# A change to a kernel

A Trainium2 kernel in Tile. Each change is traced through the code before it is run; then its result is given, and at the end why.

## The inputs

From the reference program:

~~~python
D_MODEL = 4096
BATCH = 1
SEQ = 256
DEPTH = 1
MIX_WIDTH = D_MODEL
ML_HEADS = 8
ML_DV = MIX_WIDTH // 2 // ML_HEADS
ML_DQK = ML_DV // 2
ML_WIDTH = ML_HEADS * ML_DV
ML_QK_WIDTH = ML_HEADS * ML_DQK
ML_CHUNK = 64
ML_CONV = 4
NSA_HEADS = 16
NSA_HD = (MIX_WIDTH - ML_WIDTH) // NSA_HEADS
NSA_GROUPS = 4
NSA_HPG = NSA_HEADS // NSA_GROUPS
NSA_WIDTH = NSA_HEADS * NSA_HD
NSA_KV_WIDTH = NSA_GROUPS * NSA_HD
CMP_STRIDE = 16
CMP_LEN = 2 * CMP_STRIDE
CMP_HIDDEN = 2 * NSA_HD
SEL_LEN = 64
SEL_TOPK = 16
SEL_QBLOCK = 64
WIN = 512
WIN_QBLOCK = 128
N_BRANCH = 3
REL_BUCKETS = 32
REL_MAX_DIST = 128
PLE_DIM = 256
EPS = 1e-6
NEG_INF = -1e30
FORCE_SCORE = 1e4
IN_SPLITS = (ML_QK_WIDTH, ML_QK_WIDTH, ML_WIDTH, ML_WIDTH, ML_WIDTH, ML_HEADS, ML_HEADS,
             NSA_WIDTH, NSA_KV_WIDTH, NSA_KV_WIDTH, NSA_KV_WIDTH, NSA_KV_WIDTH,
             NSA_KV_WIDTH, NSA_KV_WIDTH, NSA_HEADS * N_BRANCH, NSA_WIDTH)
IN_WIDTH = sum(IN_SPLITS)
_drawn_inputs = setup_inputs
def setup_inputs(seed: int = 0) -> dict:
    key = jax.random.key(seed)
    ks = jax.random.split(key, 20)
    L = DEPTH
    def nrm(k, shape, s):
        return s * jax.random.normal(k, shape, jnp.float32)
    return {
        'x': nrm(ks[0], (BATCH, SEQ, D_MODEL), 1.0),
        'p': nrm(ks[1], (DEPTH, BATCH, SEQ, PLE_DIM), 1.0),
        'norm_w': 1.0 + nrm(ks[2], (L, D_MODEL), 0.05),
        'w_in': nrm(ks[3], (L, D_MODEL, IN_WIDTH), D_MODEL ** -0.5),
        'ml_conv_w': nrm(ks[4], (L, ML_CONV, 2 * ML_QK_WIDTH), ML_CONV ** -0.5),
        'ml_i_bias': nrm(ks[5], (L, ML_HEADS), 0.1),
        'ml_f_bias': 3.0 + nrm(ks[6], (L, ML_HEADS), 0.5),
        'ml_head_norm_w': 1.0 + nrm(ks[7], (L, ML_HEADS, ML_DV), 0.05),
        'nsa_q_norm_w': 1.0 + nrm(ks[8], (L, NSA_HD), 0.05),
        'nsa_k_norm_w': 1.0 + nrm(ks[9], (L, N_BRANCH, NSA_HD), 0.05),
        'cmp_pe_k': nrm(ks[10], (L, CMP_LEN, NSA_HD), 0.1),
        'cmp_pe_v': nrm(ks[11], (L, CMP_LEN, NSA_HD), 0.1),
        'cmp_k_w1': nrm(ks[12], (L, CMP_LEN * NSA_HD, CMP_HIDDEN), (CMP_LEN * NSA_HD) ** -0.5),
        'cmp_k_w2': nrm(ks[13], (L, CMP_HIDDEN, NSA_HD), CMP_HIDDEN ** -0.5),
        'cmp_v_w1': nrm(ks[14], (L, CMP_LEN * NSA_HD, CMP_HIDDEN), (CMP_LEN * NSA_HD) ** -0.5),
        'cmp_v_w2': nrm(ks[15], (L, CMP_HIDDEN, NSA_HD), CMP_HIDDEN ** -0.5),
        'rel_bias': nrm(ks[16], (REL_BUCKETS, NSA_HEADS), 0.5),
        'w_out': nrm(ks[17], (L, MIX_WIDTH, D_MODEL), MIX_WIDTH ** -0.5),
        'ple_proj': nrm(ks[18], (L, PLE_DIM, D_MODEL), PLE_DIM ** -0.5),
        'ple_gate': nrm(ks[19], (L, D_MODEL, D_MODEL), D_MODEL ** -0.5),
    }
def setup_inputs(seed=0):
    import zlib
    import numpy as np
    out = dict(_drawn_inputs(seed))
    spreads = {}
    factors = {'ml_i_bias': 64.0,
     'ml_head_norm_w': 5.669,
     'nsa_q_norm_w': 8.0,
     'nsa_k_norm_w': 8.0,
     'cmp_pe_k': 8.0,
     'cmp_pe_v': 5.381,
     'rel_bias': 6.063}
    for name, (base, spread) in spreads.items():
        noise = np.random.default_rng([zlib.crc32(name.encode()), seed]).standard_normal(out[name].shape)
        drawn = base * np.exp(spread * noise) if base else spread * noise
        out[name] = __import__('jax').numpy.asarray(drawn.astype(out[name].dtype))
    for name, factor in factors.items():
        out[name] = (out[name] * factor).astype(out[name].dtype)
    return out
~~~

## The kernel

This version passes the check below. Parts that the changes do not touch are left out, as marked.

~~~python
from collections import deque
from contextlib import ExitStack
import numpy as np
import concourse.bass as bass
import concourse.tile as tile
from concourse import mybir
from concourse._compat import with_exitstack
from concourse.masks import make_identity
F32 = mybir.dt.float32
F32R = mybir.dt.float32r
AF = mybir.ActivationFunctionType
OP = mybir.AluOpType
# ... lines 13 to 27 left out
SINGLES = ["nq0", "nq1", "nq2", "nq3", "mq0", "mk0", "mq1", "mk1"]
P1, P2, P3, P4, P5 = range(-11, -6)
# ... lines 30 to 33 left out
def _plan(head, mixed, between, tail):
    p = [("C", k) for k in head]
    for m, k in zip(mixed, between):
        ms = m if isinstance(m, tuple) else (m,)
        p += [("a", x) for x in ms] + [("C", k)] + [("c", x) for x in ms]
    return p + [("C", k) for k in tail]
PROJ = [("p", 0), ("p", 1)]
# ... lines 41 to 50 stand in the diff
PLANS[1] = _plan((0,), (9, 11, 13, 3, 5, 7, 1), (2, 4, 6, 8, 10, 12, 14), (15,))
HOMES = {
    "u": {9: ("nat2", 0), 11: ("nat2", 1), 13: ("nat3", 0), 7: ("nat3", 1), 3: ("a", 0), 5: ("a", 1), 1: ("qt", None)},
    "w": {9: ("nat1", 0), 11: ("nat1", 1), 3: ("b", 0), 5: ("b", 1), 13: ("a", 0), 7: ("a", 1)},
    "x": {9: ("sq", None), 11: ("pt", None), 3: ("qt", None), 5: ("qt", None), 1: ("b", 0)},
    "y": {3: ("qt", None), 5: ("qt", None), 7: ("sq", None), 13: ("pt", None), 9: ("b", 0), 11: ("b", 1), 1: ("a", 0)},
# ... lines 57 to 64 stand in the diff
    def __init__(self, n):
        self.n, self.i, self.t = n, 0, None
@with_exitstack
def hymba_block(ctx: ExitStack, tc: tile.TileContext, a, out: bass.AP):
    nc = tc.nc
    MM = nc.tensor.matmul
    cp = ctx.enter_context(tc.tile_pool(name="consts", bufs=1))
    sm_ = ctx.enter_context(tc.tile_pool(name="smalls", bufs=1))
    wk = ctx.enter_context(tc.tile_pool(name="work", bufs=1))
    psp = ctx.enter_context(tc.tile_pool(name="psum", bufs=1, space=bass.MemoryType.PSUM))
    drp = ctx.enter_context(tc.tile_pool(name="dram", bufs=1, space=bass.MemoryType.DRAM))
    ctx.enter_context(tc.manual_schedule())
    def bank(bset, i, shape):
        if bset:
            return side(i, shape)
        return psp.tile(shape, F32, tag=f"mm{i // 2}", name=f"mm{i // 2}", bufs=2)
    def side(i, shape):
        return psp.tile(shape, F32, tag=f"sd{i}", name=f"sd{i}")
    def utile(shape):
        return wk.tile(shape, F32, tag="u", name="u", bufs=3)
# ... lines 85 to 90 left out
    def small(shape, tag, bufs=2):
        return sm_.tile(shape, F32, tag=tag, name=tag, bufs=bufs)
    later = deque()
    def const(name, shape):
        t = cp.tile(shape, F32, name=name + "_c")
        later.append(lambda: nc.sync.dma_start(t, a[name]))
# ... lines 97 to 100 left out
    warm = utile([128, 512])
    nc.vector.memset(warm, 0.0)
    nc.scalar.activation(warm[:, 0:1], warm[:, 1:2], AF.Copy)
# ... lines 104 to 116 left out
    later.append(lambda: nc.sync.dma_start(rel33[0:32, :], a["rel"]))
# ... lines 118 to 125 left out
    later.append(lambda: nc.sync.dma_start(w2, a["w2"]))
    rt = cp.tile([128, 2], F32, name="rt")
# ... lines 128 to 134 left out
    mrow = cp.tile([8, 256], F32, name="mrow")
    gt = cp.tile([128, 3, 8], F32, name="gt")
    em = cp.tile([128, 2, 8], F32, name="em")
    hss = cp.tile([128, 2, 8], F32, name="hss")
# ... lines 139 to 144 stand in the diff
    done = set()
    def step(queues=None):
        for queue in queues or (urgent, fifo):
            while queue:
                try:
                    next(queue[0])
                    return True
                except StopIteration:
                    queue.popleft()
        return False
    def step_dry(gens=dry):
        for g in list(gens):
# ... lines 157 to 159 left out
            elif got == "wait":
# ... lines 161 to 163 left out
    def require(flag):
        n = 0
        while flag not in done:
            n += 1
            assert (step() or step_dry() or step_dry(sums_of_c)) and n < 10000, flag
    def rsqrt(dst, src, n):
        nc.scalar.activation(dst, src, AF.Sqrt, scale=1.0 / n, bias=epst[0:dst.shape[0]])
        nc.vector.reciprocal(dst, dst)
    def scaled(dst, ps, t, eng):
        if eng:
            nc.scalar.activation(dst, ps, AF.Copy, scale=rt[:, t:t + 1])
        else:
            nc.vector.tensor_scalar(dst, ps, rt[:, t:t + 1], None, op0=OP.mult)
    nat = [None] * 4
    def t_rms():
        ssq = small([128, 2, 4], "ssq")
        def load(j):
            nat[j] = wk.tile([128, 2, 1024], F32, tag=f"nat{j % 2}", name=f"xn{j}")
            nc.sync.dma_start(nat[j], a["x"][:, j * 1024:(j + 1) * 1024].rearrange("(t p) c -> p t c", p=128))
        while "x15" not in done:
            yield "wait"
        load(0)
        yield "wait"
        load(1)
        for j in range(4):
            for _ in range(2):
                yield "wait"
            for t in range(2):
                nc.scalar.activation(nat[j][:, t], nat[j][:, t], AF.Square, accum_out=ssq[:, t, j:j + 1])
            yield
            if j < 2:
                load(j + 2)
        ss = small([128, 2], "ss")
        nc.vector.tensor_reduce(ss, ssq, axis=AX.X, op=OP.add)
        yield
        rsqrt(rt, ss, D)
        nc.vector.tensor_scalar(cw, knw, qnw[:, 0:1], HD ** -0.5, op0=OP.mult, op1=OP.mult)
        done.add("rt")
        yield
# ... lines 203 to 221 left out
    def evac_u(ps, flag):
        u = utile([128, 2, 512])
# ... lines 224 to 232 left out
    held = {}
    def t_c2(us):
        for kv in range(2):
            u = us[1 - kv]
# ... lines 237 to 240 left out
            nc.scalar.activation(ct[:, :, 0:128], pp[0], AF.Copy)
# ... lines 242 to 245 left out
    def t_xp():
        while "ct" not in done:
            yield "wait"
# ... lines 249 to 267 left out
    def t_small_a():
# ... lines 269 to 277 left out
        dry.append(t_onehot())
        yield
    def t_small_b():
# ... lines 281 to 289 left out
        nc.vector.scalar_tensor_tensor(na, xf, -1.0, xf, op0=OP.mult, op1=OP.min)
# ... lines 291 to 296 left out
        for t in range(2):
            c = slice(t * 128, (t + 1) * 128)
            nc.vector.tensor_tensor_scan(ft[:, c], ones, xf[:, c], 0.0, OP.mult, OP.add)
        yield
        nc.vector.tensor_sub(li, li, ft)
        nc.vector.tensor_tensor_scan(mrow[:, 0:128], li[:, 0:128], li[:, 0:128], 0.0, OP.max, OP.max)
        c0 = small([8, 1], "c0", 1)
        nc.vector.tensor_add(c0, ft[:, 127:128], mrow[:, 127:128])
        nc.vector.tensor_tensor_scan(mrow[:, 128:256], li[:, 128:256], li[:, 128:256], c0, OP.max, OP.max)
        yield
        gx = na[:, 0:128]
        nc.vector.tensor_scalar(gx, li[:, 0:128], ft[:, 127:128], None, op0=OP.add)
# ... lines 309 to 312 left out
        for i, src in enumerate((li[:, 0:128], gx, li[:, 128:256], ft[:, 0:128], ft[:, 128:256])):
            nc.tensor.transpose(p[:, i, :], src, idn[0:8, 0:8])
        yield
        nc.vector.tensor_copy(gt, p[:, 0:3, :])
        nc.scalar.activation(em, p[:, 3:5, :], AF.Exp, scale=-1.0)
        yield
    def normed(u):
# ... lines 320 to 324 left out
        nc.vector.tensor_reduce(ss, sq, axis=AX.X, op=OP.add)
        yield
        nc.scalar.activation(ss, ss, AF.Sqrt, scale=1.0 / HD, bias=epst)
        yield
        nc.vector.reciprocal(ss, ss)
        nc.vector.tensor_tensor(v, v, ss[:, :, None].to_broadcast([128, 8, 128]), op=OP.mult)
        yield
    def t_kk(us):
        sq, ss = {}, {}
        def square(br):
            sq[br] = sqtile([128, 8, 128])
            nc.scalar.activation(sq[br], us[1 - br].rearrange("p t (h d) -> p (t h) d", d=128), AF.Square)
        def total(br):
            ss[br] = small([128, 8], "ss8")
            nc.vector.tensor_reduce(ss[br], sq[br], axis=AX.X, op=OP.add)
        def root(br):
            nc.scalar.activation(ss[br], ss[br], AF.Sqrt, scale=1.0 / HD, bias=epst)
        def norm(br):
            v = us[1 - br].rearrange("p t (h d) -> p (t h) d", d=128)
            nc.vector.reciprocal(ss[br], ss[br])
            nc.vector.tensor_tensor(v, v, ss[br][:, :, None].to_broadcast([128, 8, 128]), op=OP.mult)
        def keep(br, pp):
            kh, kl = held["kh"], held["kl"]
            c = cw[:, br + 1:br + 2]
            for t in range(2):
                r = slice(t * 128, (t + 1) * 128)
                nc.scalar.activation(kh[:, :, br, r], pp[t], AF.Copy, scale=c)
                nc.vector.scalar_tensor_tensor(kl[:, :, br, r], pp[t], c, kh[:, :, br, r], op0=OP.mult, op1=OP.subtract)
# ... lines 353 to 356 left out
        square(1)
        root(0)
        yield
        total(1)
# ... lines 361 to 366 stand in the diff
        yield
        early = transposed(us[0], 0, 2)
        while "cmp" not in done:
            yield
# ... lines 371 to 376 stand in the diff
        keep(1, pp)
        yield
    def t_cmp_a(ps):
        hs = held["hs"] = pttile([128, 256])
# ... lines 381 to 385 left out
    def t_cmp_b():
# ... lines 387 to 415 left out
        nc.scalar.activation(vcmp, pv, AF.Copy)
# ... lines 417 to 419 left out
        nc.scalar.activation(kn, pk, AF.Copy, scale=ss[0:60, 0:1])
# ... lines 421 to 424 left out
        nc.vector.tensor_scalar(kct, p.rearrange("p (g b) -> p g b", b=NCMP), cw[:, 0:1], None, op0=OP.mult)
        yield
    unread = deque()
    def t_evac(ps, flag):
        held[flag] = evac_u(ps, flag)
        unread.append(flag)
        yield
    def t_nq(flag, g):
# ... lines 433 to 439 left out
        for t in range(2):
            r = slice(t * 128, (t + 1) * 128)
            nc.scalar.activation(qh[:, :, r], pp[t], AF.Copy)
            nc.vector.tensor_sub(ql[:, :, r], pp[t], qh[:, :, r])
        units = [(h, t) for h in range(4) for t in range(2)]
# ... lines 445 to 454 left out
        nc.scalar.activation(qt[:, :, 0:128], pp[0], AF.Copy)
# ... lines 456 to 461 left out
        def compressed():
# ... lines 463 to 472 left out
            for t in range(2):
                nc.vector.tensor_tensor(scv[:, 4 * t:4 * t + 4], pc[:, 4 * t:4 * t + 4],
                                        biasc[:, 8 - 8 * t:23 - 8 * t, 4 * g:4 * g + 4].rearrange("p c h -> p h c"), op=OP.add)
            m8 = small([128, 8], "mx8")
            yield
            nc.vector.tensor_reduce(m8, scv, axis=AX.X, op=OP.max)
            nc.vector.tensor_tensor(scv, scv, m8[:, :, None].to_broadcast([128, 8, NCMP]), op=OP.subtract)
# ... lines 480 to 483 left out
            nc.vector.tensor_reduce(sm, scv, axis=AX.X, op=OP.add)
            nc.vector.reciprocal(sm, sm)
            nc.vector.tensor_tensor(sm.rearrange("p (t h) -> p t h", t=2), sm.rearrange("p (t h) -> p t h", t=2),
                                    sg4[:, :, 4 * g:4 * g + 4, 0], op=OP.mult)
            yield
            nc.vector.tensor_tensor(scv, scv, sm[:, :, None].to_broadcast([128, 8, NCMP]), op=OP.mult)
# ... lines 490 to 499 left out
        def scores(i):
# ... lines 501 to 505 left out
            hi, lo = (m[:, g, :, 0:n].rearrange("p b k -> p k b") for m in (kh, kl))
# ... lines 507 to 528 left out
        def scale(i):
# ... lines 530 to 558 left out
        for i in range(11):
# ... lines 560 to 567 left out
            if i < 8:
                behind.append(lambda i=i: (coef(i), scale(i)))
# ... lines 570 to 578 left out
    def t_mqk(flag, k, j):
# ... lines 580 to 583 left out
        c = utile([128, 4, 264])
        nc.gpsimd.memset(c[:, :, 0:3], 0.0)
        yield
        nc.scalar.activation(c[:, :, 3:131], pp[0], AF.Copy)
        nc.vector.tensor_copy(c[:, :, 131:259], pp[1])
        yield
        acc = sqtile([128, 4, 256])
        for h in range(4):
            w = cwt[:, 8 * k + 4 * j + h]
            nc.vector.tensor_scalar(acc[:, h], c[:, h, 0:256], w[:, 0:1], None, op0=OP.mult)
            for i in range(1, 4):
                nc.vector.scalar_tensor_tensor(acc[:, h], c[:, h, i:i + 256], w[:, i:i + 1], acc[:, h],
                                               op0=OP.mult, op1=OP.add)
            yield
        r = wk.tile([128, 4, 256], F32, tag="qt", name="mqk", bufs=2)
        nc.scalar.activation(r, acc, AF.Silu)
        held[f"m{k}"] = r
        yield
    def t_mlstm(j):
# ... lines 603 to 617 left out
        def decay(hl):
# ... lines 619 to 623 left out
            nc.vector.tensor_tensor(tm, mb, future[:, None, :].to_broadcast([128, 2, 128]), op=OP.add)
            nc.scalar.activation(w[:, 1], mb[:, 1], AF.Exp, bias=gt[:, 1, h:h + 1], scale=-1.0)
        def decay2(hl):
            h, w, tm = 4 * j + hl, st[hl]["w"], st[hl]["tm"]
            nc.scalar.activation(w[:, 0], tm[:, 0], AF.Exp, bias=gt[:, 0, h:h + 1], scale=-1.0)
            nc.scalar.activation(w[:, 2], tm[:, 1], AF.Exp, bias=gt[:, 2, h:h + 1], scale=-1.0)
        def weigh(hl):
            sc = st[hl]["sc"] = pttile([128, 3, 128])
            nc.vector.scalar_tensor_tensor(sc, st[hl]["ps"], 128 ** -0.5, st[hl]["w"], op0=OP.mult, op1=OP.mult)
# ... lines 633 to 638 left out
        def normal(hl):
            h, n = 4 * j + hl, st[hl]["n"]
            dn = small([128, 2], "dn")
            for t in range(2):
                den = n[t][:, 256:257]
                d = dn[:, t:t + 1]
                nc.vector.tensor_tensor(d, den, em[:, t, h:h + 1], op=OP.max)
                nc.vector.scalar_tensor_tensor(d, den, -1.0, d, op0=OP.mult, op1=OP.max)
            nc.vector.reciprocal(dn, dn)
            jk = stile([128, 2, 256])
            for t in range(2):
                nc.scalar.activation(jk[:, t], n[t][:, 0:256], AF.Square, scale=dn[:, t:t + 1],
                                     accum_out=hss[:, t, h:h + 1])
                nc.scalar.activation(y[:, t, hl * 256:hl * 256 + 256], n[t][:, 0:256], AF.Copy, scale=dn[:, t:t + 1])
# ... lines 653 to 666 left out
    cb = {}
    def mixed_tiles(kp, which):
        tag, i = HOMES[which][kp]
        if tag == "pt":
            return [wk.tile([128, 4, 128], F32R, tag="pt", name="cb", bufs=2) for _ in range(2)]
        if i is None:
            t = wk.tile([128, 2, 4, 128], F32R, tag=tag, name="cb", **({"bufs": 2} if tag == "qt" else {}))
        else:
            if (which, tag) not in held:
# ... lines 676 to 681 stand in the diff
            yield "wait"
# ... lines 683 to 688 stand in the diff
            c, b = kps[i] // 2, 2 * (kps[i] % 2)
            v = f[i] = stile([128, 4, 128])
            nc.vector.tensor_add(v.rearrange("p a t -> p (a t)"), sh[c][:, b:b + 2].rearrange("p k t -> p (k t)"),
                                 sl[c][:, b:b + 2].rearrange("p k t -> p (k t)"))
            for _ in range(1 + gap):
                yield
            nc.vector.tensor_sub(v[:, 3:0:-2], v[:, 1::-1], v[:, 3:0:-2])
            nc.vector.tensor_sub(v[:, 0], v[:, 0], v[:, 3])
            nc.vector.tensor_sub(v[:, 2], v[:, 2], v[:, 0])
            for _ in range(1 + gap):
                yield
            cb[flag, kps[i]] = mixed_tiles(kps[i], flag)
            nc.scalar.activation(cb[flag, kps[i]][0], v, AF.Copy)
            yield
    def t_stat(chunks, weighted, bset=1, pace=2, pause=0):
        def chunk(c, col0, gate, flag):
            src, o = nat[col0 // 1024], col0 % 1024
            scales = col0 // 128 in weighted
            pp = [bank(bset, 2 * (c % 2) + half, [128, 2, 256]) for half in range(2)]
            for i in range(4):
                for t in range(2):
                    k = o + i * 128
                    nc.tensor.transpose(pp[i // 2][:, i % 2, t * 128:(t + 1) * 128], src[:, t, k:k + 128], idn)
# ... lines 712 to 714 left out
            for half in range(2):
                p, hs = pp[half], slice(2 * half, 2 * half + 2)
                w = [hnw[:, col0 // 128 + 2 * half + i:col0 // 128 + 2 * half + i + 1] for i in range(2)] if scales else None
                if 2 * c + half in MIXED and c >= 4:
                    f[half] = stile([128, 4, 128])
                    if scales:
                        for i in range(2):
                            nc.scalar.activation(f[half][:, 2 * i:2 * i + 2].rearrange("p a t -> p (a t)"), p[:, i],
                                                 AF.Copy, scale=w[i])
                        nc.scalar.activation(sh[c][:, hs].rearrange("p k t -> p (k t)"),
                                             f[half].rearrange("p a t -> p (a t)"), AF.Copy)
                        continue
                    nc.scalar.activation(f[half].rearrange("p a t -> p (a t)"), p.rearrange("p a t -> p (a t)"), AF.Copy)
                if scales:
                    for i in range(2):
                        nc.scalar.activation(sh[c][:, 2 * half + i], p[:, i], AF.Copy, scale=w[i])
                else:
                    nc.scalar.activation(sh[c][:, hs], p, AF.Copy)
            yield
            for half in range(2):
# ... lines 735 to 739 left out
                elif scales:
                    for i in range(2):
                        k = col0 // 128 + 2 * half + i
                        nc.vector.scalar_tensor_tensor(sl[c][:, 2 * half + i], p[:, i], hnw[:, k:k + 1],
                                                       sh[c][:, 2 * half + i], op0=OP.mult, op1=OP.subtract)
# ... lines 745 to 754 left out
            for half, v in f.items():
                cb[flag[0], 2 * c + half] = mixed_tiles(2 * c + half, flag[0])
                nc.scalar.activation(cb[flag[0], 2 * c + half][0], v, AF.Copy)
            yield
            for half, v in f.items():
                nc.vector.tensor_sub(cb[flag[0], 2 * c + half][1], v, cb[flag[0], 2 * c + half][0])
            done.add(flag + "m")
        under_way, waiting = deque(), deque(chunks)
        while under_way or waiting:
            for _ in range(len(under_way)):
                g = under_way.popleft()
                if next(g, g) is not g:
                    under_way.append(g)
            if waiting and pause <= 0 and waiting[0][2] in done:
# ... lines 769 to 775 stand in the diff
    def gemm_unit(src, mm, pre=None, post=None, kind="wide"):
        units.append(dict(src=src, mm=mm, pre=pre, post=post, kind=kind))
    ngroup = [0]
    evq = []
    def wide_group(name, w, stat_flag, post, marks=None, after=None):
        flag = f"ev_{name}"
        box = {}
        prev = evq[-2] if len(evq) >= 2 else None
        evq.append(flag)
        def start():
            if prev:
                require(prev)
            box["ps"] = [bank(0, 2 - 2 * (SINGLES.index(name) % 2), [128, 512]) for _ in range(2)]
        for u in range(16):
            def mm(hi, lo, u=u):
                for j in range(2):
# ... lines 792 to 796 left out
                    for t in range(2):
                        MM(box["ps"][t], sh[c][:, k, t * 128:(t + 1) * 128], paired(lo[:, j]), start=False, stop=last)
            def pre(u=u):
# ... lines 800 to 803 left out
            def fin(u=u):
                if marks and u % 2:
                    done.add(f"{marks}{u // 2}")
                if u == 15:
                    post(box["ps"], flag)
            gemm_unit(w[u], mm, pre, fin)
            if after:
                after(u)
    def add(*gens):
        fifo.extend(gens)
    xraw = {}
    def split_x(k):
# ... lines 816 to 819 left out
        nc.scalar.activation(sh[c][:, kk], x, AF.Copy, scale=nw[:, k:k + 1])
        nc.vector.scalar_tensor_tensor(sl[c][:, kk], x, nw[:, k:k + 1], sh[c][:, kk],
                                       op0=OP.mult, op1=OP.subtract)
    def evac(ps, flag):
        while len(unread) > 1:
            assert step()
        urgent.append(t_evac(ps, flag))
    def p1_post(name):
        kind, i = name[:2], int(name[2:])
        def post(ps, flag):
            evac(ps, flag)
            if kind == "nq":
                add(t_nq(flag, i))
# ... lines 833 to 843 stand in the diff
        box = {}
        prev = evq[-2]
        evq.append(flag)
        def pre():
            require(prev)
            box["ps"] = bank(0, 0, [128, 512])
        for u in range(4):
            def mm(hi, lo, u=u):
# ... lines 852 to 855 left out
            gemm_unit(a["w_small"][u], mm, pre if u == 0 else None,
                      (lambda: urgent.append(t_fold(box["ps"], flag))) if u == 3 else None, kind="narrow")
    cbox = {}
    def cmp_unit(u):
        def pre():
# ... lines 861 to 864 left out
        def mm(raw, _):
# ... lines 866 to 871 left out
        gemm_unit(a["w1"][u], mm, pre, (lambda: urgent.append(t_cmp_a(cbox["ps"]))) if u == 15 else None, kind="raw")
    def t_p():
        pr = utile([128, 2, 256])
# ... lines 875 to 877 left out
        nc.scalar.activation(ph, pr, AF.Copy)
# ... lines 879 to 885 left out
    def t_x1_oth(g, oth):
# ... lines 887 to 889 left out
        nc.scalar.activation(x, q6, AF.Copy)
# ... lines 891 to 895 left out
        nc.vector.scalar_tensor_tensor(nd[:, 1, 512:1024], p7, -1.0, nd[:, 1, 512:1024], op0=OP.mult, op1=OP.add)
# ... lines 897 to 902 left out
    def t_x1_own(g, own):
        while f"mix{g}" not in done:
            yield
        for j in range(2):
            for t in range(2):
                c = nat[g][:, t, 512 - 512 * j:1024 - 512 * j]
                nc.vector.tensor_add(c, own[t][j].t, c)
        done.add(f"own{g}")
        yield
    dst, same = {}, {}
    def t_in_oth(g, oth):
        p1, q5, q6, p7 = (o.t for o in oth)
        same[g] = (lambda x: x.rearrange("p (h d) -> p h d", d=256)) if g in (P4, P5) else (lambda x: x)
        f = same[g]
        if g in (P1, P2):
            us = held[f"u{g}"] = [utile([128, 2, 512]), utile([128, 2, 512])]
            d = dst[g] = lambda j, t: us[j][:, t]
        elif g == P3:
            kept = held["v"] = wk.tile([128, 2, 2, 512], F32, tag="b", name="vsw")
            d = dst[g] = lambda j, t: kept[:, t, 1 - j]
        else:
            n = g - P4
# ... lines 925 to 929 left out
        nc.scalar.activation(x, q6, AF.Copy)
        nc.scalar.activation(d(1, 0), f(p1), AF.Copy)
# ... lines 932 to 935 left out
        nc.vector.scalar_tensor_tensor(d(0, 1), f(p7), -1.0, d(0, 0), op0=OP.mult, op1=OP.add)
        done.add(f"oth{g}")
        done.add(f"mix{g}")
        yield
    def t_in_own(g, own):
# ... lines 941 to 956 stand in the diff
            dry.append(t_mix((1,), "u", "xq3"))
        elif g == P2:
            add(t_tables(), t_kk(held.pop(f"u{g}")))
        elif g == P4:
# ... lines 961 to 967 stand in the diff
        tmp = utile([128, 2, 512])
        x, v = us[0][:, 0], tmp[:, 1]
        nc.scalar.activation(tmp[:, 0], q6, AF.Copy)
        nc.scalar.activation(us[1][:, 0], p1, AF.Copy)
        nc.vector.tensor_sub(v, p1, tmp[:, 0])
        nc.vector.tensor_sub(x, q5, v)
        nc.vector.tensor_add(us[1][:, 1], p7, v)
        yield
        nc.vector.scalar_tensor_tensor(us[0][:, 1], p7, -1.0, x, op0=OP.mult, op1=OP.add)
# ... lines 977 to 983 stand in the diff
        if g == 7:
            parts = [(j, t, c) for j in range(2) for t in range(2)
                     for c in ((slice(0, 256), slice(256, 512)) if t and j else (slice(0, 512),))]
            def view(i):
                j, t, c = parts[i]
                return us[j][:, t, c], t, 512 - 512 * j + c.start, c
# ... lines 990 to 996 stand in the diff
                w = view(i)[0]
                nc.vector.tensor_tensor(w, w, pj[:, j, t, c], op=OP.mult)
            def plus(i):
                w, t, c0, c = view(i)
                n = c.stop - c.start
                nc.vector.tensor_add(w, w, x1[:, t, c0:c0 + n])
                nc.sync.dma_start(out[t * 128:(t + 1) * 128, 3072 + c0:3072 + c0 + n], w)
            for f, i in ((gate, 0), (times, 0), (plus, 0), (gate, 1), (times, 1), (gate, 2), (plus, 1), (times, 2), (gate, 3),
                         (plus, 2), (times, 3), (gate, 4), (plus, 3), (times, 4), (plus, 4)):
                f(i)
            done.add("own7")
            return
        for j in range(2):
            for t in range(2):
                nc.vector.tensor_add(us[j][:, t], own[t][j].t, us[j][:, t])
        done.add(f"own{g}")
        yield
        for j in range(2):
            u = us[j]
            nc.scalar.activation(u, u, AF.Sigmoid)
            nc.vector.tensor_tensor(u, u, pj[:, j], op=OP.mult)
            yield
            c0 = 512 - 512 * j
            nc.vector.tensor_add(u, u, x1[:, :, c0:c0 + 512])
            nc.gpsimd.dma_start(out[:, (g - 4) * 1024 + c0:(g - 4) * 1024 + c0 + 512].rearrange("(t p) c -> p t c", p=128), u)
            yield
    def t_gate_own(g, own, us):
        while f"mix{g}" not in done:
            yield
        for j in range(2):
            for t in range(2):
                nc.vector.tensor_add(us[j][:, t], own[t][j].t, us[j][:, t])
        done.add(f"own{g}")
# ... lines 1030 to 1032 left out
        for j in range(2):
            u, c0 = us[j], 512 - 512 * j
            for t in range(2):
                nc.scalar.activation(u[:, t], u[:, t], AF.Sigmoid if kind == "mo" else AF.Silu, scale=rt[:, t:t + 1])
            yield
            if kind == "mo":
                for t in range(2):
                    for h in range(2):
                        yc, n = y[:, t, c0 + 256 * h:c0 + 256 * h + 256], 4 * i + c0 // 256 + h
                        nc.vector.scalar_tensor_tensor(yc, yc, rr[:, t, n:n + 1], u[:, t, 256 * h:256 * h + 256],
                                                       op0=OP.mult, op1=OP.mult)
            else:
                nc.vector.tensor_tensor(y[:, :, c0:c0 + 512], y[:, :, c0:c0 + 512], u, op=OP.mult)
# ... lines 1046 to 1048 left out
    def emit(seq, half=None):
        for acc, s, m in seq:
            o = acc.t
            if half is not None:
                o, m = o[:, 256 * half:256 * half + 256], m[:, 128 * half:128 * half + 128]
            MM(o, s, m, start=acc.i == 0, stop=acc.i == acc.n - 1)
            acc.i += 1
    def pair_group(g, w, stat):
        plan = PLANS[g]
        bset = g % 2 if g >= -6 else 0
        mixset = "u" if g < P5 else "w" if g == P5 else stat
        before = evq[-2:]
# ... lines 1061 to 1068 stand in the diff
            if g <= -6:
                for flag in before:
                    require(flag)
            else:
# ... lines 1073 to 1075 left out
            for i, (t, j) in enumerate(((0, 0), (1, 0), (0, 1), (1, 1))):
                own[t][j].t = bank(bset, (i + 2 * (P1 < g <= -6)) % 4, [128, 512])
        def start_oth():
            if g < -6:
                while fifo:
                    step([fifo])
                shut[0] = f"oth{g}"
            else:
                require(f"own{g - 1}" if g > -6 else "ml1")
            require(f"{stat}7")
            if g >= 4:
                require(f"pj{g}")
            for i in range(4):
                oth[i].t = bank(1 - bset, i, [128, 512])
# ... lines 1090 to 1092 left out
        def product(acc, st, hi, lo):
            hi, lo = paired(hi), paired(lo)
            return [(acc, st[0], hi), (acc, st[1], hi), (acc, st[0], lo)]
        def both(*products):
            emit([p for ps in zip(*products) for p in ps])
        def mixed(kp, i):
            s = mixset if (mixset, kp) in cb else "w"
# ... lines 1100 to 1108 stand in the diff
            if g in (-1, 3):
                left[kp // 2] -= 1
                if not left[kp // 2]:
                    done.add(f"p{1 + (g == 3)}_{kp // 2}")
        first, first_a = [True], [True]
        def unit(src, split, mm, kp=None, opens=False, post=None):
            def pre():
# ... lines 1116 to 1123 left out
            units.append(dict(src=src, mm=mm, pre=pre, post=post, kind="pair", split=split))
# ... lines 1125 to 1133 left out
        def split_and_sum(r, kp=None):
# ... lines 1135 to 1138 left out
        def c_unit(kp, k, last):
            split = split_and_sum
            def mm(hi, lo):
                bl = blocks(kp)
                if last:
                    tail.append((bl, k, hi, lo))
                    if len(tail) < (4 if g == 7 else 2):
                        return
                    if g < -6:
                        for j in range(2):
# ... lines 1149 to 1157 stand in the diff
            def post():
                if k:
                    finish(kp)
            unit(w[kp, k], split, mm, kp, post=post)
        def a_units(kp):
# ... lines 1163 to 1165 left out
            def split2(r):
                raw[kp].append(r)
                opened.extend(((kp, 0), (kp, 1)))
                return split_all(r, keep=True)
            def mm1(hi, lo):
                emit(product(oth[0], blocks(kp)(0, 0), hi[:, 0], lo[:, 0]))
            def mm2(hi, lo):
                both(product(own[0][0], mixed(kp, 2), hi[:, 0], lo[:, 0]),
                     product(own[0][1], blocks(kp)(1, 0), hi[:, 1], lo[:, 1]))
            unit(w[kp, 0], split1, mm1, kp, True)
            unit(w[kp, 1], split2, mm2, kp, True)
        def c_units(kp, last):
            def mm1(hi, lo):
                both(product(oth[3], mixed(kp, 1), hi[:, 0], lo[:, 0]),
                     product(oth[1], mixed(kp, 3), hi[:, 1], lo[:, 1]))
            def mm2(hi, lo):
                both(product(oth[2], mixed(kp, 0), hi[:, 0], lo[:, 0]),
                     product(own[1][1], blocks(kp)(1, 1), hi[:, 1], lo[:, 1]))
            def post():
                finish(kp)
                if last:
                    urgent.append(t_in_oth(g, oth) if g < -6 else t_x1_oth(g, oth) if 0 <= g < 4 else t_out_oth(g, oth, us))
# ... lines 1188 to 1190 left out
            unit(None, lambda _: split_and_sum(raw[kp][1], kp), mm2, post=post)
        def p_unit(j):
            box = {}
            def pre():
                require("p")
                require(f"own{g - 1}")
                if g == 4:
                    require("r7")
                box["ps"] = [bank(1 - bset, 2 * j + t, [128, 512]) for t in range(2)]
            def mm(hi, lo):
                ps, ph, pl = box["ps"], held["ph"], held["pl"]
                for t in range(2):
                    tk = slice(t * 128, (t + 1) * 128)
                    for k in range(2):
                        MM(ps[t], ph[:, k, tk], paired(hi[:, k]), start=(k == 0), stop=False)
                        MM(ps[t], pl[:, k, tk], paired(hi[:, k]), start=False, stop=False)
                        MM(ps[t], ph[:, k, tk], paired(lo[:, k]), start=False, stop=(k == 1))
            def t_pj():
                if j == 0:
                    pj[0] = wk.tile([128, 2, 2, 512], F32, tag="a", name="pj")
                for t in range(2):
                    nc.scalar.activation(pj[0][:, j, t], box["ps"][t], AF.Copy)
# ... lines 1213 to 1219 stand in the diff
            if kind == "C":
                for k in range(2):
                    if g == P3 and i < 4:
                        for u in range(2):
                            cmp_unit(4 * i + 2 * k + u)
                    c_unit(kp, k, i >= len(plan) - (2 if g == 7 else 1 if g < -6 else 0))
            elif kind == "a":
                a_units(kp)
            elif kind == "c":
# ... lines 1229 to 1235 stand in the diff
                        after()
                    require("y5" if g == 0 else "y7")
                    load_x(g)
                units[-1]["post"] = late
        fin = units[-1]["post"]
        def end():
            if fin:
                fin()
            if g < -6:
                urgent.append(t_in_own(g, own))
                require(f"own{g}")
            elif g < 0:
                urgent.append(t_gate_own(g, own, us))
# ... lines 1249 to 1255 stand in the diff
                add(t_p())
        units[-1]["post"] = end
        units[-1]["late"] = g < -6
    done.update(f"x{c}" for c in range(8))
# ... lines 1260 to 1264 left out
    for g in (P1, P2, P3, P4):
        pair_group(g, a["w_ip"][g - P1], "x")
        if g == P1:
# ... lines 1268 to 1270 left out
    pair_group(P5, a["w_ip"][P5 - P1], "x")
# ... lines 1272 to 1278 left out
    def load(n):
        if n < 16:
            if n % 2 == 0:
                xraw[n // 2] = utile([128, 4, 256])
                nc.sync.dma_start(xraw[n // 2], a["xt"][n // 2])
        elif later:
            later.popleft()()
        raws[n] = wk.tile([128, 8, 64] if units[n]["kind"] == "narrow" else [128, 2, 512], F32, tag="raw", name="raw", bufs=RAWB)
        nc.sync.dma_start(raws[n], units[n]["src"])
# ... lines 1288 to 1291 left out
    def split_all(r, keep=False):
        hi, lo = split_tiles()
        nc.scalar.activation(hi, r, AF.Copy)
        nc.vector.tensor_sub(lo, r, hi)
        held_raw[0] -= not keep
        return hi, lo
    def split_one(r):
        hi, lo = split_tiles()
        nc.scalar.activation(hi[:, 0], r[:, 1], AF.Copy)
        nc.vector.tensor_sub(lo[:, 0], r[:, 1], hi[:, 0])
        return hi, lo
    def split_hi(n):
        if n < N and units[n]["kind"] == "wide":
            r = raws.pop(n)
            ahead[n] = (r, *split_tiles())
            nc.scalar.activation(ahead[n][1], r, AF.Copy)
    def split(n):
        if n in ahead:
            r, hi, lo = ahead.pop(n)
            nc.vector.tensor_sub(lo, r, hi)
            held_raw[0] -= 1
            splits[n] = (hi, lo)
            return
        r = raws.pop(n, None)
        if n == 0:
            hi, lo = split_tiles()
            for j in range(2):
                split_x(j)
                nc.scalar.activation(hi[:, j], r[:, j], AF.Copy)
                nc.vector.tensor_sub(lo[:, j], r[:, j], hi[:, j])
            splits[n] = (hi, lo)
            held_raw[0] -= 1
            return
        if n < 16:
            split_x(2 * n)
            split_x(2 * n + 1)
            if n == 15:
                done.add("x15")
        if units[n]["kind"] == "raw":
            splits[n] = (r, None)
        elif units[n]["kind"] == "narrow":
            hl = wk.tile([128, 8, 128], F32R, tag="whi", name="whl", bufs=LOOK + 1)
            nc.scalar.activation(hl[:, :, 0:64], r, AF.Copy)
# ... lines 1335 to 1337 left out
        elif units[n]["kind"] == "pair":
            splits[n] = units[n]["split"](r)
        else:
            splits[n] = split_all(r)
    N = len(units)
    loads = deque(n for n in range(N) if units[n]["src"] is not None)
    def load_some():
        while loads and held_raw[0] < RAWB:
# ... lines 1346 to 1352 stand in the diff
    for n in range(N):
        un, now[0] = units[n], n
        late = un.get("late")
        if n + LOOK < N and not late:
            split(n + LOOK)
        while behind:
            behind.popleft()()
        load_some()
        if un["pre"]:
            un["pre"]()
        un["mm"](*splits.pop(n))
        if un["kind"] == "raw":
            held_raw[0] -= 1
        if un["post"]:
            un["post"]()
        if late:
            split(n + LOOK)
        if n >= 3:
            step([urgent])
            if shut[0] is None or shut[0] in done:
                step([fifo])
            step_dry()
            step_dry(sums_of_c)
    while step() or step_dry():
# ... lines 1377 to 1398 left out
def _layout(i):
# ... lines 1400 to 1405 left out
    ar = {
# ... lines 1407 to 1413 left out
        "ple_proj": _blocks(i["ple_proj"][0], wide)[:, 0],
# ... lines 1415 to 1446 left out
~~~

## The check

Each version is built for the chip and then run in the instruction-level simulator with its race detector on. The run must end, and the outputs must be finite and agree with the reference within bounds. A version can fail by a data race, a semaphore race, a deadlock, NaN or inf, wrong values, a read of memory that it has not written, or a refusal by the build. The simulator fills memory that was never written with NaN and refuses most reads of bytes that still belong to an earlier tile. Tile gives a tile its slot at its first write; tiles of one tag take their slots in the order in which the code first writes them, while other ready work may be reordered; a deadlock over slots is found when the kernel is built.

## Change 1, to the kernel above

~~~diff
--- before.py
+++ after.py
@@ -41,10 +41,10 @@
 FULL = _plan((0,), (3, 5, 7, 9, 11, 13, 1), (2, 4, 6, 8, 10, 12, 14), (15,))
 SHIFT = _plan((0,), MIXED, (1, 2, 4, 6, 8, 10), (12, 14, 15))
 PLANS = {g: FULL for g in (-5, -4, -3, -2, 1, 2)}
-PLANS[P1] = _plan(range(9), (9, 11), (10, 12), (13, 14, 15))
+PLANS[P1] = _plan(range(9), (9, 11, 13), (10, 12, 14), (15,))
 PLANS[P2] = _plan((0, 1, 2, 4), (9, 11, 13, 3, 5), (6, 7, 8, 10, 12), (14, 15))
-PLANS[P3] = _plan((0, 1, 2, 4, 6), (9, 11, 5, 13), (3, 7, 8, 10), (12, 14, 15))
-PLANS[P4] = _plan((0,), (9, 11, 13, 3, 5, 1), (2, 4, 6, 7, 8, 10), (12, 14, 15))
+PLANS[P3] = _plan((0, 1, 2, 4, 6), (9, 11, 5, 13, 3), (7, 8, 10, 12, 14), (15,))
+PLANS[P4] = _plan((0,), (9, 11, 13, 3, 5, 7, 1), (2, 4, 6, 8, 10, 12, 14), (15,))
 PLANS[P5] = _plan((0, 1, 2, 4), (3, 9, 5, 11, 7), (6, 8, 10, 12, 13), (14, 15))
 PLANS[-6] = _plan((0, 1, 2, 3, 4, 5, 6, 8), (7, 9, 13), (10, 11, 12), (14, 15))
 PLANS[-5] = _plan((0,), (7, 9, 13, 11, 3, 5, 1), (2, 4, 6, 8, 10, 12, 14), (15,))
@@ -57,8 +57,8 @@
 }
 HOMES["r"] = HOMES["y"]
 PLANS[-1] = PLANS[3] = SHIFT
-PLANS[0] = _plan((0, 1, 2, 3, 4, 5, 6, 7), (9, 11, 13), (8, 10, 12), (14, 15))
-PLANS[4] = PLANS[0][:8] + PROJ + PLANS[0][8:]
+PLANS[0] = _plan((0, 1, 2, 3, 4, 5, 6), (9, 11, 13), (7, 8, 10), (12, 14, 15))
+PLANS[4] = PLANS[0][:7] + PROJ + PLANS[0][7:]
 PLANS.update({g: _plan((0,), (), (), ()) + PROJ + _plan((1,), MIXED, (2, 4, 6, 8, 10, 12), (14, 15)) for g in (5, 6)})
 PLANS[7] = _plan((0,), (), (), ()) + PROJ + _plan((), MIXED, (1, 2, 4, 6, 8, 10), (12, 14, 15))
 class Acc:
@@ -139,6 +139,7 @@
     rr = cp.tile([128, 2, 8], F32, name="rr")
     mrow_d = drp.tile([8, 256], F32, name="mrow_d")
     rext_d = drp.tile([16, 384], F32, name="rext_d")
+    cb_d = {kp: drp.tile([128, 2, 4, 128], F32R, name=f"cb_d{kp}") for kp in HOMES["u"]}
     fifo, urgent, dry, sums_of_c = deque(), deque(), [], []
     shut = [None]
     behind = deque()
@@ -361,6 +362,7 @@
         norm(0)
         yield
         root(1)
+        yield
         pp = [transposed(us[1], 0), transposed(us[1], 1)]
         yield
         norm(1)
@@ -371,6 +373,7 @@
         for i, n in enumerate(("kh", "kl")):
             held[n] = wk.tile([128, 4, 2, 256], F32R, tag=f"nat{i}", name=n)
         keep(0, pp)
+        yield
         yield
         pp = [early, transposed(us[0], 1, 3)]
         yield
@@ -676,6 +679,15 @@
                 held[which, tag] = wk.tile([128, 2, 2, 4, 128], F32R, tag=tag, name="cb")
             t = held[which, tag][:, i]
         return t[:, 0], t[:, 1]
+    def t_fetch(kps, flag, after=None):
+        while after and after not in done:
+            yield "wait"
+        for kp in kps:
+            cb[flag, kp] = mixed_tiles(kp, flag)
+            for j in range(2):
+                nc.gpsimd.dma_start(cb[flag, kp][j], cb_d[kp][:, j])
+            done.add(f"{flag}{kp // 2}m")
+            yield
     def t_mix(kps, flag, after=None, gap=0):
         f = {}
         while after and after not in done:
@@ -683,6 +695,9 @@
         for i in range(len(kps) + 1):
             if i:
                 nc.vector.tensor_sub(cb[flag, kps[i - 1]][1], f[i - 1], cb[flag, kps[i - 1]][0])
+                if flag == "u":
+                    for j in range(2):
+                        nc.gpsimd.dma_start(cb_d[kps[i - 1]][:, j], cb[flag, kps[i - 1]][j])
                 done.add(f"{flag}{kps[i - 1] // 2}m")
             if i == len(kps):
                 return
@@ -769,7 +784,7 @@
                 g = chunk(*waiting.popleft())
                 next(g)
                 under_way.append(g)
-                pause = pace
+                pause = max(pause, -0.5) + pace
             pause -= 1
             yield
     units = []
@@ -833,11 +848,11 @@
             else:
                 add(t_mqk(flag, int(kind == "mk"), i))
             if name == "nq3":
-                dry.append(t_mix((9, 11), "w", "nq3"))
-                dry.append(t_mix((3, 5), "w", "nq3"))
+                dry.append(t_fetch((9, 11), "w", "nq3"))
+                dry.append(t_fetch((3, 5), "w", "nq3"))
             if name == "mk0":
                 add(t_mlstm(0))
-                dry.append(t_mix((13, 7), "w", "ml0"))
+                dry.append(t_fetch((13, 7), "w", "ml0"))
         return post
     def small_group():
         flag = "ev_small"
@@ -941,16 +956,29 @@
         while f"mix{g}" not in done:
             yield
         d, f = dst[g], same[g]
-        for j in range(2):
-            for t in range(2):
-                nc.vector.tensor_add(d(j, t), f(own[t][j].t), d(j, t))
-        done.add(f"own{g}")
-        yield
         assert "rt" in done
-        for j in range(2):
-            for t in range(2):
-                nc.scalar.activation(d(j, t), d(j, t), AF.Copy, scale=rt[:, t:t + 1])
-            yield
+        if g >= P3:
+            tmp = [utile([128, 2, 512]), utile([128, 2, 512])]
+            for j in range(2):
+                for t in range(2):
+                    nc.scalar.activation(tmp[j][:, t], own[t][j].t, AF.Copy, scale=rt[:, t:t + 1])
+            done.add(f"own{g}")
+            yield
+            for j in range(2):
+                for t in range(2):
+                    nc.vector.scalar_tensor_tensor(d(j, t), d(j, t), rt[:, t:t + 1], f(tmp[j][:, t]),
+                                                   op0=OP.mult, op1=OP.add)
+                yield
+        else:
+            for j in range(2):
+                for t in range(2):
+                    nc.vector.tensor_add(d(j, t), f(own[t][j].t), d(j, t))
+            done.add(f"own{g}")
+            yield
+            for j in range(2):
+                for t in range(2):
+                    nc.scalar.activation(d(j, t), d(j, t), AF.Copy, scale=rt[:, t:t + 1])
+                yield
         if g == P1:
             add(t_c2(held.pop(f"u{g}")), t_small_a())
             sums_of_c.append(t_xp())
@@ -961,7 +989,7 @@
             add(t_cmp_b(), t_small_b())
         elif g == P5:
             add(t_mlstm(1))
-            dry.extend([t_mix((9,), "x"), t_mix((11, 3, 5, 1), "x", "ml1", gap=2)])
+            dry.extend([t_fetch((9,), "x"), t_fetch((11, 3, 5, 1), "x", "ml1")])
     def t_out_oth(g, oth, us):
         p1, q5, q6, p7 = (o.t for o in oth)
         us[:] = [utile([128, 2, 512]), utile([128, 2, 512])]
@@ -977,7 +1005,7 @@
         done.add(f"oth{g}")
         done.add(f"mix{g}")
         yield
-    def t_out_own(g, own, us, pj):
+    def t_out_own(g, own, us, pj, more):
         while f"mix{g}" not in done:
             yield
         x1 = nat[g - 4]
@@ -990,7 +1018,12 @@
             def gate(i):
                 j, t, c = parts[i]
                 w = view(i)[0]
-                nc.vector.tensor_add(w, own[t][j].t[:, c], w)
+                if i < 3:
+                    nc.vector.tensor_add(w, own[t][j].t, w)
+                elif i == 3:
+                    nc.vector.tensor_add(us[1][:, 1], own[1][1].t, us[1][:, 1])
+                else:
+                    nc.vector.tensor_add(w, more.t[:, c], w)
                 nc.scalar.activation(w, w, AF.Sigmoid)
             def times(i):
                 j, t, c = parts[i]
@@ -1061,8 +1094,7 @@
         evq.extend([f"own{g}"] * 2)
         nC, nM = (sum(1 for kind, _ in plan if kind == x) for x in "Ca")
         own = [[Acc(6 * nC + (0 if (t, j) == (1, 0) else 3 * nM)) for j in range(2)] for t in range(2)]
-        if g == 7:
-            own[1][1].n += 12
+        more = [Acc(12)]
         oth = [Acc(3 * nM) for _ in range(4)]
         us, pj, raw, left, tail = [], {}, {}, {c: 2 for c in range(8)}, []
         def start():
@@ -1100,9 +1132,9 @@
             return cb[s, kp][0][:, i], cb[s, kp][1][:, i]
         def new_activations(g, chunks, b):
             if g < 0:
-                add(t_stat([(c, (c * 512 + 2048) % 4096, f"p1_{c}", f"y{c}") for c in chunks], range(16), b, pace=1 + b, pause=2 - 2 * b))
+                add(t_stat([(c, (c * 512 + 2048) % 4096, f"p1_{c}", f"y{c}") for c in chunks], range(16), b, pace=1 + b / 2, pause=2 - 2 * b))
             else:
-                add(t_stat([(c, c * 512, f"p2_{c}", f"r{c}") for c in chunks], (), b, pace=1 + b, pause=2 - 2 * b))
+                add(t_stat([(c, c * 512, f"p2_{c}", f"r{c}") for c in chunks], (), b, pace=1 + b / 2, pause=2 - 2 * b))
             if b:
                 add(t_mix((3, 5, 7, MORE), "y", gap=2) if g < 0 else t_mix((3, 5, 7), "r", gap=2))
         def finish(kp):
@@ -1149,9 +1181,11 @@
                             for bl, k_, hi, lo in tail:
                                 both(*(product(own[t][j], bl(k_, t), hi[:, j], lo[:, j]) for t in range(2)))
                         return
-                    for t, j, h in ((0, 0, None), (1, 0, None), (0, 1, None), (1, 1, 0), (1, 1, 1)):
+                    more[0].t = bank(1 - bset, 0, [128, 512])
+                    for acc, t, j, h in ((own[0][0], 0, 0, None), (own[1][0], 1, 0, None), (own[0][1], 0, 1, None),
+                                         (own[1][1], 1, 1, 0), (more[0], 1, 1, 1)):
                         for bl, k_, hi, lo in tail:
-                            emit(product(own[t][j], bl(k_, t), hi[:, j], lo[:, j]), h)
+                            emit(product(acc, bl(k_, t), hi[:, j], lo[:, j]), h)
                     return
                 for j in range(2):
                     both(*(product(own[t][j], bl(k, t), hi[:, j], lo[:, j]) for t in range(2)))
@@ -1213,7 +1247,7 @@
                 if j == 1:
                     done.add(f"pj{g}")
                 yield
-            units.append(dict(src=a["ple_proj"][2 * (g - 4) + 1 - j], mm=mm, pre=pre, post=lambda: urgent.append(t_pj()),
+            units.append(dict(src=a["ple_proj"][2 * (g - 4) + 1 - j], mm=mm, pre=pre, post=lambda: urgent.appendleft(t_pj()),
                               kind="pair", split=lambda r: split_all(r)))
         marks = max(i for i, (kind, _) in enumerate(plan) if kind == "c")
         for i, (kind, kp) in enumerate(plan):
@@ -1229,7 +1263,7 @@
                 c_units(kp, i == marks)
             else:
                 p_unit(kp)
-            if i == (7 if g == 0 else 2) and 0 <= g < 4:
+            if i == (6 if g == 0 else 2) and 0 <= g < 4:
                 after = units[-1]["post"]
                 def late(after=after):
                     if after:
@@ -1249,7 +1283,7 @@
             elif g < 4:
                 urgent.append(t_x1_own(g, own))
             else:
-                urgent.append(t_out_own(g, own, us, pj[0]))
+                urgent.append(t_out_own(g, own, us, pj[0], more[0]))
             if g in (-1, 3):
                 new_activations(g, range(2, 8), 1)
             if g == 1:
@@ -1346,7 +1380,8 @@
             held_raw[0] += 1
             load(loads.popleft())
     load_some()
-    dry.extend([t_rms(), t_mix((9, 11), "u", "x15"), t_mix((13, 3, 5, 7), "u", "own-11")])
+    dry.extend([t_rms(), t_mix((9, 13), "u", "x15"), t_mix((3, 5, 7), "u", "own-11")])
+    sums_of_c.append(t_mix((11,), "u", "x15"))
     for n in range(LOOK):
         split(n)
         load_some()
~~~

### Trace

1. The diff, hunk by hunk.
- Plans P1, P3, P4: more pairs are mixed (P1 adds 13, P3 adds 3, P4 adds 7).
- `PLANS[0]`, `PLANS[4]`: head shortened to 7 units, `PROJ` inserted at index 7.
- New DRAM tiles `cb_d[kp]`, F32R, [128, 2, 4, 128], for kp in `HOMES["u"]`.
- `t_kk`: two extra `yield`s.
- New `t_fetch`: gpsimd DMA `cb_d[kp][:, j]` into `mixed_tiles(kp, flag)`.
- `t_mix`: for flag "u", gpsimd DMA of both halves into `cb_d`.
- `t_stat`: fractional `pause`.
- `p1_post`: "w" sets are fetched instead of mixed.
- `t_in_own`: for g >= P3, two `utile` temporaries (tag "u", bufs=3), ScalarE evacuation, then `scalar_tensor_tensor`.
- P5: the "x" set is fetched.
- `t_out_own`, `pair_group`: new `more` accumulator in `bank(1 - bset, 0)`; `own[1][1].n += 12` removed; `gate` rewritten.
- `new_activations`: pace 1.5 for b = 1.
- `t_pj` goes to the front of `urgent`; `late` index 6 for g = 0.
- Start: "u" mixes become (9, 13), (3, 5, 7) and (11,) on `sums_of_c`.

2. Plans: does each cover pairs 0 to 15 once? P1: 0 to 8, 9, 11, 13, 10, 12, 14, 15. P3: 0, 1, 2, 4, 6, 9, 11, 5, 13, 3, 7, 8, 10, 12, 14, 15. P4: 0, seven odd pairs 9, 11, 13, 3, 5, 7, 1, evens 2 to 14, 15. Plan 0: 0 to 6, 9, 11, 13, 7, 8, 10, 12, 14, 15. Each has 16. `nC`, `nM` and `marks` are computed from the plan. Every new mixed pair has a "u" home. In plan 0 index 6 is the last head unit, matching `i == 6` and `[:7]`.

3. P1 now needs `cb["u", 13]`; is it produced before "own-11"? `t_mix((9, 13), "u", "x15")` makes it without waiting on P1's end, so no cycle. Flags "u4m", "u6m", "u5m" are set by 9, 13, 11. Pairs 9 and 11 share the tile `held["u", "nat2"]`, halves 0 and 1, created once by the `not in held` test, whichever generator arrives first. The `require` inside `unit`'s `pre` is left out. `require` does step `sums_of_c`.

4. `cb_d` writers before readers? Fetched: "w" 9, 11, 3, 5, 13, 7 and "x" 9, 11, 3, 5, 1. Stored: 9, 13, 11, 3, 5, 7, and 1 by `t_mix((1,), "u", "xq3")`, which also has flag "u". P4 mixes all seven from "u", so all stores are traced before "nq3". In `t_mix`, half 0 is written by the ScalarE copy, half 1 by `tensor_sub` directly above the store. The DRAM tiles come from pool `drp`, so Tile tracks write then read as it does for `mrow_d`. All sets are mixes of the same `sh`, `sl` of x, so the values are interchangeable.

5. Are the DMAs legal? The Trainium skill, "DMA: Bandwidth & Descriptors", states that a float32r destination always casts and that casting DMAs run only from GpSimd. Both new DMAs use `nc.gpsimd`. Rows are 512 contiguous elements on 128 partitions. The values were already rounded to F32R by the engine writes, so a second rounding leaves them.

6. `t_in_own`, g >= P3: old result rt·(own + d); new is d·rt + tmp with tmp = rt·own. Equal up to rounding. `f(tmp[j][:, t])` views [128, 512] as [128, 2, 256] for P4, P5, as `f(own)` did. ScalarE reads PSUM, VectorE has two SBUF inputs from partition 0.

7. Slots of tag "u": can two new `tmp` tiles deadlock three slots? For P3 to P5 `d` lives in tag "b" or other homes, not in `us`. `start_oth` drains `fifo` for g < -6, so `t_kk`'s tiles of P2 are consumed by P3's mixed stage, and `shut` keeps `fifo` closed until `oth{g}`. After that up to one long-lived "u" tile is tolerable; the temporary `x` of `t_in_oth` is in omitted lines. The `tmp` readers are traced in the next two `urgent` steps, before any `t_evac`. No printed line shows a held third and fourth tile.

8. Group 7 counts. `SHIFT`-like plan: C 0, six between, three tail: nC = 10, nM = 6 with `MIXED` of six (3 to 13). `own[1][1].n` = 60 + 18 = 78. The last two C pairs give four `tail` entries, 12 matmuls per accumulator. Before: both halves in `own[1][1]`, 24 matmuls, hence +12. Now half 0 only: 12, total 78, `stop` on the last. `more` gets 4 × 3 = 12 = `Acc(12)`, `start` at its first matmul, output columns 256:512 of its own bank.

9. Do the sums add up? Columns 256:512 of `own[1][1]` hold everything but the tail; `more` holds the tail there. `parts`: 0 to 2 are (j, t) = (0,0), (0,1), (1,0), full width; 3 and 4 are (1,1) halves. `gate(3)` adds all 512 columns of `own[1][1]` into `us[1][:, 1]`, then the sigmoid covers only `w` = columns 0:256. `gate(4)` adds `more.t[:, 256:512]`, the written columns, then its sigmoid. In the order list the sigmoid of `gate 3` and `times 3` touch 0:256 only, before `gate 4`. Each term is counted once.

10. Bank of `more`: g = 7, bset = 1, `bank(0, 0)` is tag "mm0", bufs=2, held by `oth[0]` and `oth[1]`. The allocation waits for the release of `oth[0]` (p1). `t_out_oth` was queued on `urgent` at the last c unit, followed by C 10, 12, 14, 15, each two units with a `step([urgent])`, so its reads of p1 are traced before. The Trainium skill, "PSUM — Partial Sum Buffer", says `first_mm` clears bits over the whole bank; this bank belongs to `more` alone. `more` for other g has `.t` None and is never read, since only `g == 7` uses it.

11. `appendleft(t_pj())`: `t_pj` may overtake a half-run `t_out_own` of g - 1, which still reads the old `pj` in tag "a" (bufs=1). ScalarE then writes new `pj` ahead of the sigmoids in its queue, while the slot's release needs `tensor_tensor(u, u, pj[:, j])`, which needs those sigmoids. Test: `pre` requires `own{g-1}`, set before the first yield; after it remain four segments, `pj` read in segments 1 and 3. `t_out_own` is queued at the last unit's post and stepped there once; C 0 has two units, two more steps (adds: step 1; sigmoid j=0: step 2; add: step 3). The first p unit's post then puts `t_pj` in front, before segment j=1 is traced. Correction: each group has its own dict and `pj[0]` was passed by value, so j=1 still reads the old tile, traced after the new tile's first write in the one slot.

12. Following it: step count assumes `urgent` is empty and `mix{g}` done at `end`; any backlog only delays more. `require(f"own{g - 1}")` in `pre` adds steps only until `own{g-1}`; the lines of `start` are partly left out. So for g = 5: ScalarE order is sigmoid j=0, copy into new `pj`, sigmoid j=1. The copy waits for the slot, the slot waits for `tensor_tensor(u, u, pj[:, 1])`, which waits for sigmoid j=1. Under `tc.manual_schedule()` the trace order would close a cycle. Two doubts: `split(n + LOOK)` or omitted `pre` lines may step `urgent` further, and one extra step traces segment j=1 first; Tile may also reorder ready work. Each c unit's `pre` is omitted.

13. Weighing. Data flow, counts and operands close. The open risk is the tag "a" cycle of steps 11 and 12, a build-time deadlock, which rests on a one-step margin and omitted lines, and on ready work not being reordered around the waiting copy; tag "u" pressure is second. Since sigmoid j=1 is ready work of another tag that may be moved ahead, the cycle is not certain. The riskiest new access is the `pj` write, closed if the sigmoid passes it. A pass is the somewhat likelier forecast.

Verdict before the run: it passes the check (chance of passing: 57 in 100).

### Result

The version deadlocked.

~~~text
DeadlockException: Deadlock detected!
Tile pj_15505 (needed by I-15506, InstActivation from kernel.py::1246) is waiting for a slot of tag 'a' of pool 'work' (bufs=1); all of that tag's slots are held by pj_15025.
Tile raw_15552 (needed by I-15553, InstDMACopy from kernel.py::1321) is waiting for a slot of tag 'raw' (without tag= or offset=, a tile's tag is its name) of pool 'work' (bufs=6); all of that tag's slots are held by raw_15387, raw_15405, raw_15423, raw_15445, raw_15469, raw_15489.
If the tiles on a line above must be live at the same time, raise bufs= for their tag or give some of them another tag.
  line 1478, in kernel: with tile.TileContext(nc) as tc:
~~~

## Trying a fix

Steps 11 and 12 found it: `appendleft(t_pj())` lets `pj_15505` be written (I-15506) before the last reader of `pj_15025`, tag 'a', bufs=1, is traced. The `raw` line follows from the stall. Queue order must put `t_out_own` first; `append` supplies that without more SBUF.

~~~diff
--- before.py
+++ after.py
@@ -1248,5 +1248,5 @@
                     done.add(f"pj{g}")
                 yield
-            units.append(dict(src=a["ple_proj"][2 * (g - 4) + 1 - j], mm=mm, pre=pre, post=lambda: urgent.appendleft(t_pj()),
+            units.append(dict(src=a["ple_proj"][2 * (g - 4) + 1 - j], mm=mm, pre=pre, post=lambda: urgent.append(t_pj()),
                               kind="pair", split=lambda r: split_all(r)))
         marks = max(i for i, (kind, _) in enumerate(plan) if kind == "c")
~~~

With `append`, `t_pj` runs only after the queued `t_out_own` has traced both reads of the old `pj`, so the one slot of tag 'a' comes free. `start_oth` still requires `pj{g}`, and `require` steps the queue until it is done. What remains is risk that this deadlock hid another: `more` taking a third `mm0` tile in group 7, or the race detector rejecting something in the new DRAM path. Chance of passing: 85 in 100.

The patched version passed the check.

The run confirms the cause: with `urgent.append(t_pj())` the build completes and the check passes; the patched version was not run on a chip. The patch cures the fault for the check and gives up only the early turn of `t_pj` in `urgent`. No hunk was tested alone.

## Why change 1 failed

The rule that decides the case comes from the check's description: Tile gives a tile its slot at its first write. With one slot, that write waits for the last use of the old tile. So neither that use nor anything it needs may stand, in an engine's order, behind the new first write or behind an instruction that waits for it. Here sigmoid j=1 stands behind the copy into the new `pj` on ScalarE, and the last read of the old `pj` needs that sigmoid. Before the change `urgent.append(t_pj())` protected these lines, since `step` advances `queue[0]` until it ends.

On a chip. The build stops while the instructions are being ordered, so no program exists and nothing reaches a chip.

The trace in hindsight. Steps 11 and 12 built the cycle correctly. Their count of three steps agrees with the printed lines, but parts of `start` and of the units' `pre` are left out, so it is the message that shows that the new `pj` was written while the old one still held the slot. Step 13 discarded it: "Since sigmoid j=1 is ready work of another tag that may be moved ahead, the cycle is not certain." It assumed that the sigmoid would be lifted over the blocked copy, and closed on "closed if the sigmoid passes it", which is no line of code. Step 12 had already noted that under `tc.manual_schedule()` the trace order would close the cycle. The printed `step` also shows that a backlog in `urgent` keeps the inversion, and that `require(f"own{g - 1}")` is met before either `pj` read. The printed lines pointed to a deadlock.

Step 10 has a harmless slip: `_plan` puts C 10 before the last c units, so only C 12, 14 and 15 follow. The second risk, tag "u" pressure from `tmp`, stands unchanged in the patched version, which passes.

To carry over. When a change alters the order of generators in a manually scheduled kernel, take each tag whose slots can all be held when one of them first writes a tile. Check that neither the last use that frees a slot nor anything it needs stands, in an engine's order, behind that first write or behind an instruction that waits for it. In such a kernel a cycle found in trace order stands unless a line of the code, printed or left out, breaks it.
